# A change to a kernel

A Trainium2 kernel in raw Bass. Each change is traced through the code before it is run; then its result is given, and at the end why.

## The inputs

From the reference program:

~~~python
D_MODEL = 1024
BATCH = 1
SEQ = 512
DEPTH = 2
GRID_W = 64
MIX_WIDTH = 2 * D_MODEL
FOURIER_WIDTH = MIX_WIDTH // 2
N_FOURIER_GROUPS = 4
FOURIER_GROUP = FOURIER_WIDTH // N_FOURIER_GROUPS
ATTN_WIDTH = MIX_WIDTH - FOURIER_WIDTH
HEAD_DIM = 128
N_Q_HEADS = ATTN_WIDTH // HEAD_DIM
N_KV_HEADS = 2
Q_PER_KV = N_Q_HEADS // N_KV_HEADS
KV_WIDTH = N_KV_HEADS * HEAD_DIM
Q_BLOCK = 128
ROPE_THETA = 10000.0
ROPE_AXIS_DIM = HEAD_DIM // 2
RNN_WIDTH = MIX_WIDTH
N_RNN_BLOCKS = 16
RNN_BLOCK = RNN_WIDTH // N_RNN_BLOCKS
CONV_WIDTH = 4
CONV_LEFT = 2
RG_LRU_C = 8.0
NORM_EPS = 1e-6
EVEN_IN_WIDTH = 2 * FOURIER_WIDTH + ATTN_WIDTH + 2 * KV_WIDTH + ATTN_WIDTH
EVEN_SPLITS = (FOURIER_WIDTH,
               2 * FOURIER_WIDTH,
               2 * FOURIER_WIDTH + ATTN_WIDTH,
               2 * FOURIER_WIDTH + ATTN_WIDTH + KV_WIDTH,
               2 * FOURIER_WIDTH + ATTN_WIDTH + 2 * KV_WIDTH)
DEPTH_2 = 1
CHUNK = 64
EPS = 1e-6
GDN_HEADS = 8
GDN_DK = 128
def setup_inputs(seed=0):
    out = dict(first_inputs(seed))
    for name, value in second_inputs(seed + 1).items():
        if name != "x":
            out[name + "_2"] = value
    return out
def setup_inputs(seed=0):
    import zlib
    import numpy as np
    out = dict(_drawn_inputs(seed))
    spreads = {}
    factors = {'q_gain': 8.0,
     'k_gain': 4.675,
     'gate_a_b': 8.0,
     'gate_x_b': 5.785,
     'gdn_out_norm_w_2': 3.96,
     'hgrn_out_norm_w_2': 2.722,
     'norm_xattn_w_2': 5.196,
     'norm_mem_w_2': 5.15,
     'router_group_b_2': 64.0,
     'router_expert_b_2': 30.743,
     'final_norm_w_2': 7.628,
     'norm_ffn_w_2': 8.0}
    for name, (base, spread) in spreads.items():
        noise = np.random.default_rng([zlib.crc32(name.encode()), seed]).standard_normal(out[name].shape)
        drawn = base * np.exp(spread * noise) if base else spread * noise
        out[name] = jnp.asarray(drawn.astype(out[name].dtype))
    for name, factor in factors.items():
        out[name] = (out[name] * factor).astype(out[name].dtype)
    return out
~~~

## The kernel

This version passes the check below. Parts that the changes do not touch are left out, as marked.

~~~python
from contextlib import ExitStack
import numpy as np
import concourse.bass as bass
from concourse import mybir
F32 = mybir.dt.float32
F32R = mybir.dt.float32r
I32 = mybir.dt.int32
U32 = mybir.dt.uint32
ACT = mybir.ActivationFunctionType
ALU = mybir.AluOpType
AX = mybir.AxisListType
P = 128
SEQ = 512
NT = SEQ // P
D = 1024
KD = D // P
HD = 128
# ... lines 18 to 20 left out
NQ, NKV = 8, 2
RNN = 2048
RB = RNN // P
BATCH = 4
HEADS = 8
QC = 64
MEM = 256
XH, XD = 4, 256
# ... lines 29 to 31 left out
BLK = 64
NRB = SEQ // BLK
OVER = 2 * SEQ // BLK - 1
# ... lines 35 to 50 left out
    col = (s % grid_w).astype(np.float32)[:, None] * inv[None, :]
# ... lines 52 to 75 left out
def build(nc, io):
    ctx = ExitStack()
    sems = {}
    REUSED = {
# ... lines 80 to 88 left out
        "h_q": ("g_R4", 2 * HEADS),
# ... lines 90 to 96 stand in the diff
        "xa_sc": ("at_sc", NQ * NT),
        "xa_tr": ("at_tr", NQ * NT),
# ... lines 99 to 146 left out
    def after(name, n):
        return sem(name), (REUSED[name][1] + n if name in REUSED else n)
    def sem(name):
        if name in REUSED:
            name = REUSED[name][0]
        if name not in sems:
            sems[name] = ctx.enter_context(nc.semaphore(name))
        return sems[name]
# ... lines 155 to 169 left out
    def view(name, region, shape, dtype=F32, at=0):
        return nc.alloc_sbuf_tensor_at(name, shape, dtype, offset=regions + region * REG + at)
    masks = place("masks", [P, 13, P])
    ident, m_le, m_gt, m_addT, m_addS = (masks[:, k] for k in range(5))
# ... lines 174 to 184 left out
    psum = [ctx.enter_context(nc.psum_tensor(f"bank{b}", [P, 512], F32)) for b in range(8)]
# ... lines 186 to 190 left out
    units, panels = [], []
    split_of = []
    def unit(src, split=True):
# ... lines 194 to 201 left out
    def panel(srcs, evac, nj=4):
        us = [unit(s) for s in srcs]
        for u in us[:-1]:
            used_total[0] += 1
            u["free"] = ("unit_used", used_total[0])
        p = dict(units=[u["split"] for u in us], evac=evac, nj=nj, done=done_total[0], at=evac_total[evac])
        done_total[0] += nj
        evac_total[evac] += nj
        us[-1]["free"] = ("panel_done", done_total[0])
        panels.append(p)
        return len(panels) - 1
    def wcol(w, c0, k0=0, rows=D):
        return [w[k:k + 512, c0:c0 + 512].rearrange("(k p) n -> p k n", p=P) for k in range(k0, k0 + rows, 512)]
# ... lines 215 to 219 left out
    pn = {}
# ... lines 221 to 240 left out
    pn["i"] = [panel(wcol(w2, C2[3] + c), "A") for c in (0, 512)]
    pn["og_b"] = [panel(wcol(w2, C2[4] + c), "A") for c in (0, 512)]
# ... lines 243 to 251 stand in the diff
    xs = view("xs", 3, [P, NT, D])
# ... lines 253 to 278 left out
    qkvT = view("qkvT", 3, [P, 3 * HEADS, SEQ])
# ... lines 280 to 283 left out
    gs = [[view(f"gs{e}_{k}", 0, [P, 2, P], at=8192 * e + 1024 * k) for k in range(8)] for e in range(2)]
    nm16 = [view(f"nm16_{e}", 0, [P, 2, 2, P], at=8192 * e + 3072) for e in range(2)]
    nm2 = [view(f"nm2_{e}", 0, [P, 2, 2, P], at=8192 * e + 5120) for e in range(2)]
    u_tok = view("u_tok", 6, [P, NT, HEADS, P])
# ... lines 288 to 291 left out
    y_hi, y_lo = view("y_hi", 4, [P, KD, SEQ], F32R), view("y_lo", 5, [P, KD, SEQ], F32R)
# ... lines 293 to 299 stand in the diff
    hexp = view("hexp", 5, [P, HEADS, SEQ])
# ... lines 301 to 304 left out
    mem_tok, mem_xs = view("mem_tok", 5, [P, MEM // P, D]), view("mem_xs", 5, [P, MEM // P, D], at=8192)
    memT_hi, memT_lo = view("memT_hi", 6, [P, KD, MEM], F32R), view("memT_lo", 6, [P, KD, MEM], F32R, at=8192)
# ... lines 307 to 313 stand in the diff
    zeros = nc.alloc_sbuf_tensor_at("zeros", [P, P], F32, offset=rope_at + 3200)
# ... lines 315 to 358 left out
    y_rows = view("y_rows", 6, [BLK, D], at=4096)
    picked = [view(f"picked{t}", 1 + t // 2, [P, 2, D], at=8192 * (t % 2)) for t in range(NT)]
    last_gain = view("last_gain", 4, [P, D])
    G_EVEN, G_ODD, G_MIX, G_X, G_MEM, CONV_B, LB, LAM = 0, 8, 16, 24, 32, 40, 56, 72
    CONV_W, GATE_AB, GATE_XB, CONV2 = PAR1, PAR1 + 64, PAR1 + 96, PAR2
    SS, RS, DECAY, HALF, LBC, OML, ST, SUMS = 0, 4, 8, 40, 72, 80, 96, 136
    T0, T1, T2, T3 = 200, 232, 264, 296
    ABC, GG, BETA, NBETA, CUM, ECUM, EREST, SB, ELAST, L2, DEC8 = 328, 392, 424, 456, 488, 520, 552, 584, 616, 648, 712
    qk_gain = small[:, ABC:ABC + 2 * HD].rearrange("p (k d) -> p k d", d=HD)
    def col(c, n=1):
        return small[:, c:c + n]
    def pcol(c, n=1):
        return par[:, c:c + n]
    def f32(ap):
        return ap.bitcast(F32)
    class Chain:
# ... lines 375 to 379 left out
        def wait(self):
            self.eng.wait_ge(self.sem, self.n)
        def link(self, ins):
            self(ins)
            self.wait()
# ... lines 385 to 394 stand in the diff
    block = ctx.enter_context(nc.Block())
# ... lines 396 to 408 left out
                sp.dma_start(raw[s][:], u["src"]).then_inc(sem(f"raw_in{s}"), 16)
# ... lines 410 to 483 left out
        rows = OVER * BLK // 10
# ... lines 485 to 497 left out
        pool.wait_ge(sem("norm_rows"), rows_at["final"] + NT)
# ... lines 499 to 503 left out
                pool.wait_ge(sem("g_M"), 2 * (2 * h + e) + 2)
# ... lines 505 to 511 left out
                part(e, nm16[e][:, 0], 3).then_inc(sem("g_M128"), 1)
# ... lines 513 to 521 left out
        pool.wait_ge(sem("norm_rows"), rows_at["ffn"] + NT)
# ... lines 523 to 547 left out
            pool.wait_ge(sem("norm_rows"), rows_at["last"] + t + 1)
# ... lines 549 to 551 left out
    def _(pe):
        stage_n = [0]
        def stage(wait=True):
            stage_n[0] += 1
            if wait:
                together(pe, stage_n[0])
        def gemm(ps, act_in, feature, ntok=SEQ):
            for p in ps:
                pan = panels[p]
                if p >= 2:
                    old = panels[p - 2]
                    pe.wait_ge(sem("evac_act" if old["evac"] == "A" else "evac_dve"), old["at"] + old["nj"])
                for ui, m in enumerate(pan["units"]):
                    pe.wait_ge(sem("lo_done"), m + 1)
                    last_unit = ui == len(pan["units"]) - 1
                    wh, wl = w_hi[m % SPL], w_lo[m % SPL]
                    for j in range(pan["nj"]):
                        for k in range(4):
                            kk = 4 * ui + k
                            ah, al = act_in(kk)
                            first, last = kk == 0, last_unit and k == 3
                            if feature:
                                js = slice(j * P, j * P + P)
                                pairs = [(wh[:, k, js], ah), (wl[:, k, js], ah), (wh[:, k, js], al)]
                                out = psum[4 * (p % 2) + j][:, 0:ntok]
                            else:
                                js = slice(j * P, j * P + P)
                                pairs = [(ah[:, js], wh[:, k]), (ah[:, js], wl[:, k]), (al[:, js], wh[:, k])]
                                out = psum[4 * (p % 2) + j][:]
                            for x, (st, mv) in enumerate(pairs):
                                mm = pe.matmul(out, st, mv, start=first and x == 0, stop=last and x == 2)
                        if last_unit:
# ... lines 584 to 596 stand in the diff
        pe.wait_ge(sem("masks_in"), 32)
# ... lines 598 to 602 left out
        pe.wait_ge(sem("norm_lo"), feat_at["even"] + KD)
# ... lines 604 to 627 left out
        pe.wait_ge(sem("evac_act"), old["at"] + old["nj"])
# ... lines 629 to 637 left out
        stage(wait=False)
# ... lines 639 to 688 left out
        pe.wait_ge(sem("norm_lo"), feat_at["odd"] + KD)
# ... lines 690 to 703 left out
        stage(wait=False)
# ... lines 705 to 711 left out
        pe.wait_ge(sem("norm_lo"), feat_at["mix"] + KD)
        gemm(pn["qkv2"], hT, True)
        pe.wait_ge(sem("ab_lo"), 1)
        last = panels[pn["qkv2"][-1]]
        pe.wait_ge(sem("evac_dve"), last["at"] + last["nj"])
# ... lines 717 to 742 left out
        EE = (0, 1)
        def bank(e, b):
            return psum[4 * e + b]
        def two(e, b, at, f, inc=None):
            for c in range(2):
                mm = pe.matmul(bank(e, b)[:, at + c * P:at + c * P + P], *f(c), start=True, stop=True)
            if inc:
                mm.then_inc(sem(inc), 1)
        def two_T(e, b, at, f, inc=None):
            for c in range(2):
# ... lines 753 to 770 stand in the diff
            for e in EE:
# ... lines 772 to 786 left out
            for e in EE:
                pe.wait_ge(sem("g_8"), g(e) + 1)
# ... lines 789 to 795 stand in the diff
                    pe.wait_ge(sem(("g_R8", "g_J0", "g_J1")[lv]), g(e) + 1)
# ... lines 797 to 813 stand in the diff
# ... lines 814 to 833 left out
            if t < NT - 1:
                for h in range(HEADS):
                    mm = pe.matmul(psum[4 + h // 4][:, (h % 4) * P:(h % 4) * P + P], qkvT[:, 2 * HEADS + h, ts], vnew[:, h],
                                   start=True, stop=True)
# ... lines 838 to 857 stand in the diff
        gemm(pn["q"], hT, True)
        gemm(pn["i"], hT, False)
        last = panels[pn["i"][-1]]
        pe.wait_ge(sem("evac_act"), last["at"] + last["nj"])
        for h in range(HEADS):
            pe.wait_ge(*after("h_kd", h + 1))
            for t in range(NT):
                tr = pe.transpose(psum[h][:, t * P:t * P + P], forget[:, h, t * P:t * P + P], ident)
            tr.then_inc(sem("h_kdT"), 1)
# ... lines 867 to 873 left out
        for t in range(NT):
# ... lines 875 to 883 left out
            for h in range(HEADS):
# ... lines 885 to 895 left out
                if h % 4 == 3:
# ... lines 897 to 945 stand in the diff
# ... lines 946 to 949 left out
        for t in range(NT):
            pe.wait_ge(sem("norm_rows"), rows_at["ffn"] + t + 1)
            for f in range(KD):
                tr = pe.transpose(psum[f][:, t * P:t * P + P], xs[:, t, f * P:f * P + P], ident)
# ... lines 954 to 1041 left out
    def _(act):
        stage_n = [0]
        next_hi = [0]
        def stage(wait=True):
            stage_n[0] += 1
            act.activation(mark_a[0:1, 0:1], mark_a[0:1, 1:2], ACT.Copy).then_inc(sem("act_stage"), 1)
            if wait:
                together(act, stage_n[0])
# ... lines 1050 to 1058 left out
        def gemm(ps, evac, ahead=SPL):
            for x, p in enumerate(ps):
                m0 = panels[p]["units"][0]
                hi_to(m0 + 2)
                if x and evac:
                    read(ps[x - 1], x - 1, evac)
                hi_to(m0 + len(panels[p]["units"]))
            if ahead:
                hi_to(next_hi[0] + 1)
            if evac:
                read(ps[-1], len(ps) - 1, evac)
            hi_to(panels[ps[-1]]["units"][-1] + 1 + ahead)
        def read(p, x, evac):
            for j in range(panels[p]["nj"]):
                act.wait_ge(sem("panel_done"), panels[p]["done"] + j + 1)
                ins = evac(x, j, psum[4 * (p % 2) + j])
                if panels[p]["evac"] == "A":
# ... lines 1076 to 1091 stand in the diff
            act.activation(pcol(c, n), psum[k][:, 0:n], ACT.Copy).then_inc(sem("par_done"), 1)
        act.wait_ge(sem("lam_abs"), 1)
        act.activation(col(T1, 32), col(T0, 32), ACT.Exp, scale=-1.0).then_inc(sem("lam_exp"), 1)
# ... lines 1095 to 1122 left out
        stage(wait=False)
# ... lines 1124 to 1193 left out
        stage(wait=False)
# ... lines 1195 to 1197 left out
        act.wait_ge(sem("norm_rows"), rows_at["final"] + NT)
# ... lines 1199 to 1203 left out
            act.wait_ge(sem("evac_dve"), last["at"] + last["nj"])
# ... lines 1205 to 1224 left out
        act.activation(col(T1, 32), col(T1, 32), ACT.Exp, scale=-1.0).then_inc(sem("g_act"), 1)
# ... lines 1226 to 1228 left out
        act.activation(col(ECUM, 32), psum[0][:, 0:32], ACT.Exp).then_inc(sem("g_ecum"), 1)
        act.activation(col(EREST, 32), psum[1][:, 0:32], ACT.Exp).then_inc(sem("g_ecum"), 1)
        EE = (0, 1)
# ... lines 1232 to 1247 stand in the diff
            for e in EE:
# ... lines 1249 to 1251 left out
            for e in EE:
                act.wait_ge(sem("g_R4"), g(e) + 1)
                act.activation(nm2[e][:, 0], gbank(e, 3, 256), ACT.Copy).then_inc(sem("g_8"), 1)
            for lv in range(3):
# ... lines 1256 to 1265 stand in the diff
                act.wait_ge(*after("s_ope", 2 * t + hg + 1))
                act.activation(u_tok[:, t, 4 * hg:4 * hg + 4], psum[2 + hg][:].rearrange("p (h d) -> p h d", d=P),
                               ACT.Copy).then_inc(sem("s_o"), 1)
        def branch(b, w_panels):
            act.wait_ge(sem("o_var"), 1 + (1 if b == "b" else 0))
# ... lines 1271 to 1281 stand in the diff
        gemm(pn["f"], to(lambda x, j: forget[:, 4 * x + j], ACT.Sigmoid))
        gemm(pn["q"], to(lambda x, j: hqT[:, 4 * x + j], ACT.Copy, scale=HD ** -0.5))
# ... lines 1284 to 1292 left out
        for h in H8:
            act.wait_ge(*after("h_q", h + 1))
            act.activation(hexp[:, h], hcum[:, h], ACT.Exp, scale=-1.0).then_inc(sem("h_en"), 1)
        for h in H8:
# ... lines 1297 to 1303 stand in the diff
            for hg in range(2):
                act.wait_ge(*after("hs_ope", 2 * t + hg + 1))
                act.activation(hintra[:, t, 4 * hg:4 * hg + 4], psum[4 + 2 * (t % 2) + hg][:].rearrange("p (h d) -> p h d", d=P),
                               ACT.Copy).then_inc(sem("hs_o"), 1)
# ... lines 1308 to 1323 stand in the diff
            h, t = i // NT, i % NT
# ... lines 1325 to 1346 stand in the diff
        gemm(pn["xo"], None)
# ... lines 1348 to 1435 left out
    def _(dve):
        own = Chain(dve, "dve_own")
        stage_n = [0]
        next_lo = [0]
        def stage(wait=True):
            stage_n[0] += 1
            dve.memset(mark_d[0:1, 0:1], 0.0).then_inc(sem("dve_stage"), 1)
            if wait:
                together(dve, stage_n[0])
# ... lines 1445 to 1451 left out
        def gemm(ps, evac, ahead=SPL):
            for x, p in enumerate(ps):
                m0 = panels[p]["units"][0]
                lo_to(m0 + 2)
                if x and evac:
                    read(ps[x - 1], x - 1, evac)
                lo_to(m0 + len(panels[p]["units"]))
            if ahead:
                lo_to(next_lo[0] + 1)
            if evac:
                read(ps[-1], len(ps) - 1, evac)
            lo_to(panels[ps[-1]]["units"][-1] + 1 + ahead)
        def read(p, x, evac):
            for j in range(panels[p]["nj"]):
                dve.wait_ge(sem("panel_done"), panels[p]["done"] + j + 1)
                evac(x, j, psum[4 * (p % 2) + j]).then_inc(sem("evac_dve"), 1)
        def add_to(dst):
            def evac(x, j, bank):
# ... lines 1470 to 1476 stand in the diff
            dve.wait_ge(sem("norm_std"), norm_at[name] + 1)
            own.link(dve.reciprocal(col(RS, nt), col(RS, nt)))
            for t in range(nt):
                if gain is None:
                    ins = dve.tensor_scalar(out[:, t], src[:, t], col(RS + t), None, ALU.mult)
# ... lines 1482 to 1492 stand in the diff
            own.link(dve.tensor_tensor(e, e, tmp, ALU.mult))
# ... lines 1494 to 1537 left out
        last = panels[pn["qkv"][-1]]
        dve.wait_ge(sem("evac_act"), last["at"] + last["nj"])
# ... lines 1540 to 1635 left out
        stage(wait=False)
# ... lines 1637 to 1640 left out
        dve.wait_ge(sem("norm_rows"), rows_at["final"] + NT)
# ... lines 1642 to 1659 left out
        def th(c):
            return col(c, 32).rearrange("p (t h) -> p t h", h=HEADS)
# ... lines 1662 to 1683 left out
        EE = (0, 1)
        def gbank(e, b, at=0):
# ... lines 1686 to 1710 stand in the diff
                q = qkvT[:, h, cs(e)].rearrange("p (c j) -> p c j", j=P)
                dve.tensor_tensor(q, q, gs[e][0][:], ALU.mult).then_inc(sem("g_qdec"), 1)
# ... lines 1713 to 1723 left out
            grow("g_R4pe", 3, "g_R4")
# ... lines 1725 to 1737 stand in the diff
# ... lines 1738 to 1758 left out
        def branch(b, w_panels):
# ... lines 1760 to 1769 left out
            own.wait()
            for t in range(NT):
# ... lines 1772 to 1785 stand in the diff
                def evac(x, j, bank):
                    f = 4 * x + j
# ... lines 1788 to 1793 stand in the diff
# ... lines 1794 to 1797 left out
        last = panels[pn["q"][-1]]
        dve.wait_ge(sem("evac_act"), last["at"] + last["nj"])
# ... lines 1800 to 1809 left out
        for h in H8:
# ... lines 1811 to 1815 left out
            own.wait()
            dve.tensor_tensor(cum, col(T0 + 8 * h, 8).unsqueeze(2).to_broadcast([P, SEQ // QC, QC]), cum, ALU.subtract).then_inc(sem("h_d"), 1)
# ... lines 1818 to 1824 stand in the diff
                              m_hgrn.unsqueeze(1).to_broadcast([P, NT, P]), ALU.mult)
# ... lines 1826 to 1840 left out
# ... lines 1841 to 1877 stand in the diff
# ... lines 1878 to 1947 left out
        for dst, of in ((eid, iota[:, 0:NE]), (first, start[:])):
# ... lines 1949 to 2033 left out
    io = {name: nc.dram_tensor(name, a.shape, mybir.dt.from_np(a.dtype), kind="ExternalInput").ap()
          for name, a in arrays.items()}
# ... lines 2036 to 2039 left out
~~~

## The check

Each version is built for the chip and then run in the instruction-level simulator with its race detector on. The run must end, and the outputs must be finite and agree with the reference within bounds. A version can fail by a data race, a semaphore race, a deadlock, NaN or inf, wrong values, a read of memory that it has not written, or a refusal by the build. The simulator fills memory that was never written with NaN and refuses most reads of bytes that still belong to an earlier tile.

## Change 1, to the kernel above

~~~diff
--- before.py
+++ after.py
@@ -90,7 +90,6 @@
         "h_d": ("g_R8", 2 * HEADS),
         "h_kd": ("g_J0", 2 * HEADS),
         "hs_S": ("g_J1", 2 * HEADS),
-        "h_kdT": ("g_row", 2 * HEADS),
         "h_in": ("g_gram", 2 * HEADS),
         "hs_kv": ("g_qk", 2 * HEADS),
         "hs_ope": ("g_NT", 2 * HEADS),
@@ -243,9 +242,9 @@
     pn["gate_b"] = [panel(wcol(w2, C2[6] + c), "A") for c in (0, 512)]
     pn["br_b"] = [panel(wcol(io["w_branch_b_2"][0], c), "D") for c in (0, 512)]
     pn["mix_out"] = [panel(wcol(io["w_out_2"][0], c), "D") for c in (0, 512)]
-    pn["xq"] = [panel(wcol(io["xattn_wq_2"][0], c), "A") for c in (0, 512)]
     pn["xk"] = [panel(wcol(io["xattn_wkv_2"][0], c), "A") for c in (0, 512)]
     pn["xv"] = [panel(wcol(io["xattn_wkv_2"][0], D + c), "A", nj=MEM // P) for c in (0, 512)]
+    pn["xq"] = [panel(wcol(io["xattn_wq_2"][0], c), "A") for c in (0, 512)]
     pn["xo"] = [panel(wcol(io["xattn_wo_2"][0], c), "D") for c in (0, 512)]
     resid = view("resid", 0, [P, NT, D])
     hT_hi, hT_lo = view("hT_hi", 1, [P, KD, SEQ], F32R), view("hT_lo", 2, [P, KD, SEQ], F32R)
@@ -293,7 +292,7 @@
     osq = {"a": view("osq_a", 0, [P, HEADS, P]), "b": view("osq_b", 6, [P, HEADS, P])}
     merged = view("merged", 7, [P, KD, SEQ])
     gate_b = view("gate_b", 6, [P, KD, SEQ])
-    mg_hi, mg_lo = view("mg_hi", 3, [P, KD, SEQ], F32R), view("mg_lo", 4, [P, KD, SEQ], F32R)
+    mg_hi, mg_lo = view("mg_hi", 3, [P, KD, SEQ], F32R), view("mg_lo", 1, [P, KD, SEQ], F32R)
     forget = view("forget", 0, [P, HEADS, SEQ])
     hqT = view("hqT", 3, [P, HEADS, SEQ])
     hv = view("hv", 4, [P, NT, D])
@@ -307,7 +306,7 @@
     xqT, xkT = view("xqT", 3, [P, KD, SEQ]), view("xkT", 4, [P, KD, MEM])
     xv = view("xv", 4, [P, MEM // P, D], at=8192)
     xpT = [view(f"xpT{b}", 7, [P, MEM // P, SEQ], at=4096 * b) for b in range(2)]
-    xprobs = [view(f"xprobs{b}", 7, [P, MEM], at=8192 + 1024 * b) for b in range(2)]
+    xprobs = [view(f"xprobs{b}", 7, [P, MEM], at=8192 + 1024 * b) for b in range(4)]
     xo_hi, xo_lo = view("xo_hi", 5, [P, KD, SEQ], F32R), view("xo_lo", 6, [P, KD, SEQ], F32R)
     scan_mask = nc.alloc_sbuf_tensor_at("scan_mask", [P, SEQ], F32, offset=rope_at)
     out_norm = nc.alloc_sbuf_tensor_at("out_norm", [P, 2, HD], F32, offset=rope_at + 2048)
@@ -385,10 +384,12 @@
     unit_free = {u["split"]: u["free"] for u in units if u["split"] is not None}
     rows_at, norm_at, feat_at = {}, {}, {}
     r = n = f = 0
-    for name, tiles, features in (("even", NT, KD), ("odd", NT, KD), ("final", NT, 0), ("mix", NT, KD), ("x", NT, KD),
-                                  ("mem", MEM // P, KD), ("ffn", NT, 0), ("last", NT, 0)):
+    for name, tiles, features in (("even", NT, KD), ("odd", NT, KD), ("final", NT, 0), ("mix", NT, KD), ("mem", MEM // P, KD),
+                                  ("x", NT, KD), ("ffn", NT, 0), ("last", NT, 0)):
         rows_at[name], norm_at[name], feat_at[name] = r, n, f
         r, n, f = r + tiles, n + 1, f + features
+    def mem_bank(f):
+        return psum[4 * (pn["xk"][0] % 2) + f // 2][:, (f % 2) * MEM:(f % 2) * MEM + MEM]
     def together(eng, k):
         eng.wait_ge(sem("act_stage"), k)
         eng.wait_ge(sem("dve_stage"), k)
@@ -584,13 +585,12 @@
                             mm.then_inc(sem("panel_done"), 1)
                     if not last_unit:
                         mm.then_inc(sem("unit_used"), 1)
-        def norm(name, nt=NT):
-            for t in range(nt):
+        def norm(name):
+            for t in range(NT):
                 pe.wait_ge(sem("norm_rows"), rows_at[name] + t + 1)
                 for f in range(KD):
-                    src = mem_xs if name == "mem" else xs
-                    tr = pe.transpose(psum[f][:, t * P:t * P + P], src[:, t, f * P:f * P + P], ident)
-                    if t == nt - 1:
+                    tr = pe.transpose(psum[f][:, t * P:t * P + P], xs[:, t, f * P:f * P + P], ident)
+                    if t == NT - 1:
                         tr.then_inc(sem("norm_T"), 1)
         def hT(k):
             return hT_hi[:, k], hT_lo[:, k]
@@ -753,18 +753,21 @@
                 mm = pe.transpose(bank(e, b)[:, at + c * P:at + c * P + P], f(c), ident)
             if inc:
                 mm.then_inc(sem(inc), 1)
+        def tile(h, f, e, c):
+            t = 2 * e + c
+            return qkvT[:, f * HEADS + h, t * P:t * P + P]
+        def rows_gram(h):
+            for e in EE:
+                two(e, 0, 0, lambda c: (col(GG + (2 * e + c) * HEADS + h).to_broadcast([P, P]), m_le))
+                two(e, 0, 256, lambda c: (tile(h, 1, e, c), tile(h, 1, e, c)), "g_gram")
+        def keys_queries(h):
+            for e in EE:
+                two(e, 2, 0, lambda c: (tile(h, 1, e, c), tile(h, 0, e, c)), "g_qk")
+        rows_gram(0)
+        keys_queries(0)
         for h in range(HEADS):
             def g(e):
                 return 2 * h + e
-            def tile(f, e, c):
-                t = 2 * e + c
-                return qkvT[:, f * HEADS + h, t * P:t * P + P]
-            for e in EE:
-                if h:
-                    pe.wait_ge(sem("g_uw"), 2 * (g(e) - 2) + 2)
-                two(e, 0, 0, lambda c: (col(GG + (2 * e + c) * HEADS + h).to_broadcast([P, P]), m_le), "g_row")
-                two(e, 1, 0, lambda c: (tile(1, e, c), tile(1, e, c)), "g_gram")
-                two(e, 2, 0, lambda c: (tile(1, e, c), tile(0, e, c)), "g_qk")
             for e in EE:
                 pe.wait_ge(sem("g_M"), 2 * g(e) + 2)
                 two_T(e, 3, 0, lambda c: gs[e][2][:, c], "g_NT")
@@ -789,7 +792,6 @@
                 pe.wait_ge(sem("g_R4"), g(e) + 1)
                 two(e, 0, 0, lambda c: (nm2[e][:, 0, c], gs[e][7][:, c]), "g_R8pe")
             for lv in range(3):
-                off = (gs, gs, nm16)[lv]
                 b1, b2 = ((1, 2), (3, 0), (1, 2))[lv]
                 for e in EE:
                     o = (gs[e][0], gs[e][1], nm16[e][:, 0])[lv]
@@ -797,17 +799,23 @@
                     pe.wait_ge(sem(("g_M32", "g_M64", "g_M128")[lv]), g(e) + 1)
                     two_T(e, b1, 0, lambda c: gs[e][7][:, c])
                     two(e, b1, 256, lambda c: (o[:, c], gs[e][7][:, c]), f"g_TYpe{lv}")
+                if lv == 2 and h + 1 < HEADS:
+                    rows_gram(h + 1)
                 for e in EE:
                     pe.wait_ge(sem(f"g_TY{lv}"), g(e) + 1)
                     two(e, b2, 0, lambda c: (nm2[e][:, 0, c], nm2[e][:, 1, c]), f"g_Jpe{lv}")
             for e in EE:
-                two_T(e, 3, 0, lambda c: tile(1, e, c))
-                two_T(e, 3, 256, lambda c: tile(2, e, c), "g_kvT")
+                two_T(e, 3, 0, lambda c: tile(h, 1, e, c))
+                two_T(e, 3, 256, lambda c: tile(h, 2, e, c), "g_kvT")
             for e in EE:
                 pe.wait_ge(sem("g_J2"), g(e) + 1)
                 pe.wait_ge(sem("g_kv"), g(e) + 1)
-                two(e, 0, 0, lambda c: (gs[e][7][:, c], nm2[e][:, 1, c]))
-                two(e, 0, 256, lambda c: (nm2[e][:, 0, c], gs[e][7][:, c]), "g_uwpe")
+                two(e, 1, 0, lambda c: (gs[e][7][:, c], nm2[e][:, 1, c]))
+                two(e, 1, 256, lambda c: (nm2[e][:, 0, c], gs[e][7][:, c]), "g_uwpe")
+            if h + 1 < HEADS:
+                keys_queries(h + 1)
+                for e in EE:
+                    pe.wait_ge(sem("g_uw"), 2 * g(e) + 2)
         stage()
         for t in range(NT):
             s_in = gstate[t % 2]
@@ -838,20 +846,25 @@
                     if h % 4 == 3:
                         mm.then_inc(sem("s_ds"), 1)
         def branch(b, w_panels):
-            last = panels[pn["gate_" + b][-1]]
-            pe.wait_ge(sem("evac_act"), last["at"] + last["nj"])
             o = u_tok[:].rearrange("p t h d -> p t (h d)") if b == "a" else hintra[:].rearrange("p t h d -> p t (h d)")
-            for t in range(NT):
-                pe.wait_ge(sem("y_rows"), t + 1 + (NT if b == "b" else 0))
-                for f in range(KD):
-                    tr = pe.transpose(psum[f][:, t * P:t * P + P], o[:, t, f * P:f * P + P], ident)
-                    if t == NT - 1:
-                        tr.then_inc(sem("y_T"), 1)
+            gate = pn["gate_" + b]
+            gemm(gate[0:1], hT, True)
+            for half in range(2):
+                last = panels[(pn["og_" + b] + gate)[1 + half]]
+                pe.wait_ge(sem("evac_act"), last["at"] + last["nj"])
+                for t in range(NT):
+                    pe.wait_ge(sem("y_rows"), t + 1 + (NT if b == "b" else 0))
+                    for f in range(4):
+                        c = (4 * half + f) * P
+                        tr = pe.transpose(psum[4 * (gate[1 - half] % 2) + f][:, t * P:t * P + P], o[:, t, c:c + P], ident)
+                        if t == NT - 1:
+                            tr.then_inc(sem("y_T"), 1)
+            pe.wait_ge(sem("y_lo"), 4 + (KD if b == "b" else 0))
+            gemm(gate[1:2], hT, True)
             pe.wait_ge(sem("y_lo"), KD + (KD if b == "b" else 0))
             gemm(w_panels, lambda k: (y_hi[:, k], y_lo[:, k]), True)
         stage()
         gemm(pn["og_a"], hT, False)
-        gemm(pn["gate_a"], hT, True)
         branch("a", pn["br_a"])
         stage()
         gemm(pn["f"], hT, True)
@@ -897,49 +910,61 @@
                     mm.then_inc(sem("hs_ope"), 1)
         stage()
         gemm(pn["og_b"], hT, False)
-        gemm(pn["gate_b"], hT, True)
         branch("b", pn["br_b"])
         stage()
-        pe.wait_ge(*after("mg_lo", 2))
-        gemm(pn["mix_out"], lambda k: (mg_hi[:, k], mg_lo[:, k]), False)
-        stage()
-        norm("x")
-        pe.wait_ge(sem("norm_lo"), feat_at["x"] + KD)
-        norm("mem", MEM // P)
+        def merged_in(k):
+            if k % 4 == 0:
+                pe.wait_ge(*after("mg_lo", k // 4 + 1))
+            return mg_hi[:, k], mg_lo[:, k]
+        gemm(pn["mix_out"], merged_in, False)
+        stage(wait=False)
+        last = panels[pn["mix_out"][0]]
+        pe.wait_ge(sem("evac_dve"), last["at"] + last["nj"])
+        for t in range(MEM // P):
+            pe.wait_ge(sem("norm_rows"), rows_at["mem"] + t + 1)
+            for f in range(KD):
+                tr = pe.transpose(mem_bank(f)[:, t * P:t * P + P], mem_xs[:, t, f * P:f * P + P], ident)
+                if t == MEM // P - 1:
+                    tr.then_inc(sem("norm_T"), 1)
         pe.wait_ge(sem("norm_lo"), feat_at["mem"] + KD)
         def memT(k):
             return memT_hi[:, k], memT_lo[:, k]
-        gemm(pn["xq"], hT, True)
         gemm(pn["xk"], memT, True, MEM)
         gemm(pn["xv"], memT, False)
+        last = panels[pn["xv"][-1]]
+        pe.wait_ge(sem("evac_act"), last["at"] + last["nj"])
+        norm("x")
+        pe.wait_ge(sem("norm_lo"), feat_at["x"] + KD)
+        gemm(pn["xq"], hT, True)
         stage()
         n_x = XH * NT
         def xscores(i):
             h, t = i // NT, i % NT
-            if i >= 2:
-                pe.wait_ge(*after("xa_exp", i - 1))
+            if i >= 4:
+                pe.wait_ge(*after("xa_exp", i - 3))
             for c in range(2):
-                mm = pe.matmul(psum[i % 2][:, 0:MEM], xqT[:, 2 * h + c, t * P:t * P + P], xkT[:, 2 * h + c],
+                mm = pe.matmul(psum[i % 4][:, 0:MEM], xqT[:, 2 * h + c, t * P:t * P + P], xkT[:, 2 * h + c],
                                start=c == 0, stop=c == 1)
             mm.then_inc(sem("xa_sc"), 1)
         def xattend(h):
             pe.wait_ge(*after("xa_pT", NT * (h + 1)))
-            if h >= 2:
-                pe.wait_ge(*after("xa_lo", 2 * (h - 2) + 2))
+            if h:
+                pe.wait_ge(*after("xa_lo", 2 * h))
             for c in range(2):
                 for m in range(MEM // P):
-                    mm = pe.matmul(psum[4 + 2 * (h % 2) + c][:], xv[:, m, h * XD + c * P:h * XD + c * P + P], xpT[h % 2][:, m],
+                    mm = pe.matmul(psum[6 + c][:], xv[:, m, h * XD + c * P:h * XD + c * P + P], xpT[h % 2][:, m],
                                    start=m == 0, stop=m == MEM // P - 1)
                 mm.then_inc(sem("xa_av"), 1)
-        xscores(0)
+        for i in range(3):
+            xscores(i)
         for i in range(n_x):
-            if i + 1 < n_x:
-                xscores(i + 1)
+            if i + 3 < n_x:
+                xscores(i + 3)
             pe.wait_ge(*after("xa_norm", i + 1))
             if i >= 2:
                 pe.wait_ge(*after("xa_pT", i - 1))
             for m in range(MEM // P):
-                tr = pe.transpose(psum[2 + i % 2][:, m * P:m * P + P], xprobs[i % 2][:, m * P:m * P + P], ident)
+                tr = pe.transpose(psum[4 + i % 2][:, m * P:m * P + P], xprobs[i % 4][:, m * P:m * P + P], ident)
             tr.then_inc(sem("xa_tr"), 1)
             if i % NT == 1 and i >= NT:
                 xattend(i // NT - 1)
@@ -1076,16 +1101,21 @@
                     ins.then_inc(sem("evac_act"), 1)
         def to(dst, func=ACT.Copy, **kw):
             return lambda x, j, bank: act.activation(dst(x, j), bank[:], func, **kw)
-        def norm(name, src, g, hi, nt=NT):
+        def norm_rows(name, src, nt=NT):
             for t in range(nt):
                 act.activation((mem_xs if name == "mem" else xs)[:, t], src[:, t], ACT.Square,
                                accum_out=col(SS + t)).then_inc(sem("norm_ss"), 1)
             act.wait_ge(sem("norm_var"), norm_at[name] + 1)
             act.activation(col(RS, nt), col(SS, nt), ACT.Sqrt).then_inc(sem("norm_std"), 1)
+        def norm_T(name, g, hi, nt=NT):
+            for f in range(KD):
+                act.wait_ge(sem("norm_T"), feat_at[name] + (f | 1 if name == "mem" else f) + 1)
+                bank = mem_bank(f) if name == "mem" else psum[f][:]
+                act.activation(hi[:, f], bank, ACT.Copy, scale=pcol(g + f)).then_inc(sem("norm_hi"), 1)
+        def norm(name, src, g, hi):
+            norm_rows(name, src)
             if hi is not None:
-                for f in range(KD):
-                    act.wait_ge(sem("norm_T"), feat_at[name] + f + 1)
-                    act.activation(hi[:, f], psum[f][:, 0:nt * P], ACT.Copy, scale=pcol(g + f)).then_inc(sem("norm_hi"), 1)
+                norm_T(name, g, hi)
         hi_to(2)
         for k, (n, c) in enumerate(((104, 0), (128, PAR1), (96, PAR2))):
             act.wait_ge(sem("par_T"), k + 1)
@@ -1232,16 +1262,20 @@
         def gbank(e, b, at=0, n=256):
             return psum[4 * e + b][:, at:at + n].rearrange("p (x c j) -> p x c j", c=2, j=P) if n == 512 \
                 else psum[4 * e + b][:, at:at + n].rearrange("p (c j) -> p c j", j=P)
+        def exp_rows(h):
+            for e in EE:
+                act.wait_ge(sem("g_gram"), 2 * h + e + 1)
+                act.activation(gs[e][0][:], gbank(e, 0), ACT.Exp).then_inc(sem("g_EB"), 1)
+        def decays(h):
+            for e in EE:
+                act.wait_ge(sem("g_D"), 2 * (2 * h + e) + 2)
+                act.activation(gs[e][2][:], gs[e][2][:], ACT.Exp, scale=-1.0).then_inc(sem("g_dec"), 1)
+                act.activation(gs[e][1][:], gs[e][1][:], ACT.Exp).then_inc(sem("g_dec"), 1)
+        exp_rows(0)
+        decays(0)
         for h in range(HEADS):
             def g(e):
                 return 2 * h + e
-            for e in EE:
-                act.wait_ge(sem("g_row"), g(e) + 1)
-                act.activation(gs[e][0][:], gbank(e, 0), ACT.Exp).then_inc(sem("g_EB"), 1)
-            for e in EE:
-                act.wait_ge(sem("g_D"), 2 * g(e) + 2)
-                act.activation(gs[e][2][:], gs[e][2][:], ACT.Exp, scale=-1.0).then_inc(sem("g_dec"), 1)
-                act.activation(gs[e][1][:], gs[e][1][:], ACT.Exp).then_inc(sem("g_dec"), 1)
             for e in EE:
                 act.wait_ge(sem("g_2pe"), g(e) + 1)
                 act.activation(nm2[e][:], gbank(e, 0, 0, 512), ACT.Copy).then_inc(sem("g_2"), 1)
@@ -1256,10 +1290,13 @@
                 for e in EE:
                     act.wait_ge(sem(f"g_TYpe{lv}"), g(e) + 1)
                     act.activation(nm2[e][:], gbank(e, (1, 3, 1)[lv], 0, 512), ACT.Copy).then_inc(sem(f"g_TY{lv}"), 1)
+            if h + 1 < HEADS:
+                exp_rows(h + 1)
+                decays(h + 1)
             for e in EE:
                 act.wait_ge(sem("g_uwpe"), g(e) + 1)
-                act.activation(u_tok[:, 2 * e:2 * e + 2, h], gbank(e, 0), ACT.Copy).then_inc(sem("g_uw"), 1)
-                act.activation(qkvT[:, HEADS + h, 256 * e:256 * e + 256], psum[4 * e][:, 256:512], ACT.Copy).then_inc(sem("g_uw"), 1)
+                act.activation(u_tok[:, 2 * e:2 * e + 2, h], gbank(e, 1), ACT.Copy).then_inc(sem("g_uw"), 1)
+                act.activation(qkvT[:, HEADS + h, 256 * e:256 * e + 256], psum[4 * e + 1][:, 256:512], ACT.Copy).then_inc(sem("g_uw"), 1)
         stage()
         for t in range(NT):
             for hg in range(2):
@@ -1271,11 +1308,18 @@
             act.activation(col(ST, 32), col(ST, 32), ACT.Sqrt).then_inc(sem("o_std"), 1)
             gemm(pn["og_" + b], to(lambda x, j: og[:, j, x * 512:x * 512 + 512], ACT.Silu))
             dst = merged if b == "a" else gate_b
-            gemm(pn["gate_" + b], to(lambda x, j: dst[:, 4 * x + j], ACT.Sigmoid))
+            gate = pn["gate_" + b]
+            gemm(gate[0:1], to(lambda x, j: dst[:, j], ACT.Sigmoid))
             for f in range(KD):
                 act.wait_ge(sem("y_T"), f + 1 + (KD if b == "b" else 0))
-                act.activation(y_hi[:, f], psum[f][:], ACT.Copy).then_inc(sem("y_hi"), 1)
+                act.activation(y_hi[:, f], psum[4 * (gate[1 - f // 4] % 2) + f % 4][:], ACT.Copy).then_inc(sem("y_hi"), 1)
+            gemm(gate[1:2], to(lambda x, j: dst[:, 4 + j], ACT.Sigmoid))
             gemm(w_panels, None)
+            if b == "b":
+                last = panels[w_panels[0]]
+                for k in range(2):
+                    act.wait_ge(sem("evac_dve"), last["at"] + 4 * k + 4)
+                    act.activation(mg_hi[:, 4 * k:4 * k + 4], merged[:, 4 * k:4 * k + 4], ACT.Copy).then_inc(sem("mg_hi"), 1)
         stage()
         branch("a", pn["br_a"])
         stage()
@@ -1297,7 +1341,7 @@
             act.wait_ge(*after("h_d", h + 1))
             act.activation(hcum[:, h], hcum[:, h], ACT.Exp).then_inc(sem("h_ed"), 1)
         for h in H8:
-            act.wait_ge(*after("h_kdT", h + 1))
+            act.wait_ge(sem("h_kdT"), h + 1)
             act.activation(hkd[:, h], psum[h][:].rearrange("p (t d) -> p t d", d=P), ACT.Copy).then_inc(sem("h_kdev"), 1)
         stage()
         for t in range(NT):
@@ -1308,16 +1352,18 @@
         stage()
         branch("b", pn["br_b"])
         stage()
-        for k in range(2):
-            act.activation(mg_hi[:, 4 * k:4 * k + 4], merged[:, 4 * k:4 * k + 4], ACT.Copy).then_inc(sem("mg_hi"), 1)
+        act.wait_ge(*after("mem_in", 16))
+        norm_rows("mem", mem_tok, MEM // P)
         gemm(pn["mix_out"], None)
-        stage()
-        norm("x", resid, G_X, hT_hi)
-        act.wait_ge(*after("mem_in", 16))
-        norm("mem", mem_tok, G_MEM, memT_hi, MEM // P)
-        gemm(pn["xq"], to(lambda x, j: xqT[:, 4 * x + j]))
+        stage(wait=False)
+        norm_T("mem", G_MEM, memT_hi, MEM // P)
+        last = panels[pn["mix_out"][-1]]
+        act.wait_ge(sem("evac_dve"), last["at"] + last["nj"])
+        norm_rows("x", resid)
         gemm(pn["xk"], lambda x, j, bank: act.activation(xkT[:, 4 * x + j], bank[:, 0:MEM], ACT.Copy))
         gemm(pn["xv"], to(lambda x, j: xv[:, j, x * 512:x * 512 + 512]))
+        norm_T("x", G_X, hT_hi)
+        gemm(pn["xq"], to(lambda x, j: xqT[:, 4 * x + j]))
         stage()
         n_x = XH * NT
         def xevac(i):
@@ -1325,22 +1371,23 @@
             act.wait_ge(*after("xa_tr", i + 1))
             if h >= 2:
                 act.wait_ge(*after("xa_av", 2 * (h - 2) + 2))
-            act.activation(xpT[h % 2][:, :, t * P:t * P + P], psum[2 + i % 2][:, 0:MEM].rearrange("p (k s) -> p k s", s=P),
+            act.activation(xpT[h % 2][:, :, t * P:t * P + P], psum[4 + i % 2][:, 0:MEM].rearrange("p (k s) -> p k s", s=P),
                            ACT.Copy).then_inc(sem("xa_pT"), 1)
         def xhead_hi(h):
             for c in range(2):
                 act.wait_ge(*after("xa_av", 2 * h + c + 1))
-                act.activation(xo_hi[:, 2 * h + c], psum[4 + 2 * (h % 2) + c][:], ACT.Copy).then_inc(sem("xa_hi"), 1)
+                act.activation(xo_hi[:, 2 * h + c], psum[6 + c][:], ACT.Copy).then_inc(sem("xa_hi"), 1)
         for i in range(n_x):
             act.wait_ge(*after("xa_max", i + 1))
+            if i >= 4:
+                act.wait_ge(*after("xa_tr", i - 3))
+            act.activation(xprobs[i % 4][:], psum[i % 4][:, 0:MEM], ACT.Exp, bias=col(T0 + i), scale=XD ** -0.5,
+                           accum_out=col(SUMS + i)).then_inc(sem("xa_exp"), 1)
             if i >= 2:
-                act.wait_ge(*after("xa_tr", i - 1))
-            act.activation(xprobs[i % 2][:], psum[i % 2][:, 0:MEM], ACT.Exp, bias=col(T0 + i), scale=XD ** -0.5,
-                           accum_out=col(SUMS + i)).then_inc(sem("xa_exp"), 1)
-            if i:
-                xevac(i - 1)
+                xevac(i - 2)
             if i % NT == 3 and i >= NT:
                 xhead_hi(i // NT - 1)
+        xevac(n_x - 2)
         xevac(n_x - 1)
         xhead_hi(XH - 1)
         stage()
@@ -1470,7 +1517,7 @@
                 d = dst[:, j, x * 512:x * 512 + 512]
                 return dve.tensor_tensor(d, bank[:], d, ALU.add)
             return evac
-        def norm(name, src, g, hi, lo, nt=NT, rows=None, gain=None):
+        def norm_rows(name, src, nt=NT, rows=None, gain=None):
             out = rows if rows is not None else (mem_xs if name == "mem" else xs)
             dve.wait_ge(sem("norm_ss"), rows_at[name] + nt)
             dve.tensor_scalar(col(SS, nt), col(SS, nt), 1.0 / D, EPS, ALU.mult, ALU.add).then_inc(sem("norm_var"), 1)
@@ -1482,11 +1529,15 @@
                 else:
                     ins = dve.scalar_tensor_tensor(out[:, t], src[:, t], col(RS + t), gain[:], ALU.mult, ALU.mult)
                 ins.then_inc(sem("norm_rows"), 1)
+        def norm_T(name, g, hi, lo, nt=NT):
+            for f in range(KD):
+                dve.wait_ge(sem("norm_hi"), feat_at[name] + (f | 1 if name == "mem" else f) + 1)
+                bank = mem_bank(f) if name == "mem" else psum[f][:]
+                dve.scalar_tensor_tensor(lo[:, f], bank, pcol(g + f), f32(hi[:, f]), ALU.mult, ALU.subtract).then_inc(sem("norm_lo"), 1)
+        def norm(name, src, g, hi, lo, **kw):
+            norm_rows(name, src, **kw)
             if hi is not None:
-                for f in range(KD):
-                    dve.wait_ge(sem("norm_hi"), feat_at[name] + f + 1)
-                    dve.scalar_tensor_tensor(lo[:, f], psum[f][:, 0:nt * P], pcol(g + f), f32(hi[:, f]),
-                                             ALU.mult, ALU.subtract).then_inc(sem("norm_lo"), 1)
+                norm_T(name, g, hi, lo)
         def softplus(z, e, out, tmp, n):
             own.link(dve.tensor_scalar(tmp, e, 2.0, None, ALU.add))
             own.link(dve.reciprocal(tmp, tmp))
@@ -1686,25 +1737,31 @@
             return psum[4 * e + b][:, at:at + 256].rearrange("p (c j) -> p c j", j=P)
         def mask2(m):
             return m.unsqueeze(1).to_broadcast([P, 2, P])
+        def per_tok(h, c, e):
+            return th(c)[:, 2 * e:2 * e + 2, h:h + 1].to_broadcast([P, 2, P])
+        def exponents(h):
+            for e in EE:
+                diff = nm16[e][:, 1]
+                dve.wait_ge(sem("g_EB"), 2 * h + e + 1)
+                if h:
+                    dve.wait_ge(sem("g_M128"), 2 * h + e - 1)
+                own.link(dve.tensor_tensor(diff, gbank(e, 0), per_tok(h, CUM, e), ALU.subtract))
+                dve.tensor_tensor(gs[e][2][:], diff, mask2(m_addS), ALU.add).then_inc(sem("g_D"), 1)
+                dve.tensor_tensor(gs[e][1][:], diff, mask2(m_addT), ALU.add).then_inc(sem("g_D"), 1)
+                own(dve.tensor_copy(th(ELAST)[:, 2 * e:2 * e + 2, h:h + 1], gs[e][0][:, :, P - 1:P]))
+        def scaled_gram(h):
+            for e in EE:
+                dve.wait_ge(sem("g_dec"), 2 * (2 * h + e) + 2)
+                for c in range(2):
+                    dve.scalar_tensor_tensor(gs[e][2][:, c], gbank(e, 0, 256)[:, c], col(NBETA + (2 * e + c) * HEADS + h),
+                                             gs[e][2][:, c], ALU.mult, ALU.mult).then_inc(sem("g_M"), 1)
+        exponents(0)
+        scaled_gram(0)
         for h in range(HEADS):
             def g(e):
                 return 2 * h + e
-            def per_tok(c, e):
-                return col(c, 32).rearrange("p (t h) -> p t h", h=HEADS)[:, 2 * e:2 * e + 2, h:h + 1].to_broadcast([P, 2, P])
             def cs(e):
                 return slice(256 * e, 256 * e + 256)
-            for e in EE:
-                dve.wait_ge(sem("g_EB"), g(e) + 1)
-                own.link(dve.tensor_tensor(gs[e][7][:], gbank(e, 0), per_tok(CUM, e), ALU.subtract))
-                dve.tensor_tensor(gs[e][2][:], gs[e][7][:], mask2(m_addS), ALU.add).then_inc(sem("g_D"), 1)
-                dve.tensor_tensor(gs[e][1][:], gs[e][7][:], mask2(m_addT), ALU.add).then_inc(sem("g_D"), 1)
-                own(dve.tensor_copy(th(ELAST)[:, 2 * e:2 * e + 2, h:h + 1], gs[e][0][:, :, P - 1:P]))
-            for e in EE:
-                dve.wait_ge(sem("g_dec"), 2 * g(e) + 2)
-                dve.wait_ge(sem("g_gram"), g(e) + 1)
-                for c in range(2):
-                    dve.scalar_tensor_tensor(gs[e][2][:, c], gbank(e, 1)[:, c], col(NBETA + (2 * e + c) * HEADS + h),
-                                             gs[e][2][:, c], ALU.mult, ALU.mult).then_inc(sem("g_M"), 1)
             for e in EE:
                 dve.wait_ge(sem("g_qk"), g(e) + 1)
                 own(dve.tensor_tensor(intraT[:, h, 2 * e:2 * e + 2], gbank(e, 2), gs[e][1][:], ALU.mult))
@@ -1725,13 +1782,17 @@
             grow("g_R8pe", 0, "g_R8")
             grow("g_Jpe0", 2, "g_J0")
             grow("g_Jpe1", 0, "g_J1")
+            if h + 1 < HEADS:
+                exponents(h + 1)
             grow("g_Jpe2", 2, "g_J2")
             for e in EE:
                 dve.wait_ge(sem("g_kvT"), g(e) + 1)
-                own(dve.tensor_tensor(nm2[e][:, 0], gbank(e, 3), per_tok(SB, e), ALU.mult))
+                own(dve.tensor_tensor(nm2[e][:, 0], gbank(e, 3), per_tok(h, SB, e), ALU.mult))
                 vs = qkvT[:, 2 * HEADS + h, cs(e)].rearrange("p (c j) -> p c j", j=P)
-                own(dve.tensor_tensor(vs, gbank(e, 3), per_tok(EREST, e), ALU.mult))
-                dve.tensor_tensor(nm2[e][:, 1], gbank(e, 3, 256), per_tok(BETA, e), ALU.mult).then_inc(sem("g_kv"), 1)
+                own(dve.tensor_tensor(vs, gbank(e, 3), per_tok(h, EREST, e), ALU.mult))
+                dve.tensor_tensor(nm2[e][:, 1], gbank(e, 3, 256), per_tok(h, BETA, e), ALU.mult).then_inc(sem("g_kv"), 1)
+            if h + 1 < HEADS:
+                scaled_gram(h + 1)
         stage()
         for t in range(NT):
             s_in, s_out = gstate[t % 2], gstate[(t + 1) % 2]
@@ -1772,14 +1833,16 @@
                 own(dve.tensor_tensor(o[:, t], o[:, t], w, ALU.mult))
             own.wait()
             gemm(pn["og_" + b], None)
-            gemm(pn["gate_" + b], None)
             last = panels[pn["og_" + b][-1]]
             dve.wait_ge(sem("evac_act"), last["at"] + last["nj"])
             for t in range(NT):
                 dve.tensor_tensor(o[:, t], o[:, t], og[:, t].rearrange("p (h d) -> p h d", d=HD), ALU.mult).then_inc(sem("y_rows"), 1)
+            gate = pn["gate_" + b]
+            gemm(gate[0:1], None)
             for f in range(KD):
                 dve.wait_ge(sem("y_hi"), f + 1 + (KD if b == "b" else 0))
-                dve.tensor_tensor(y_lo[:, f], psum[f][:], f32(y_hi[:, f]), ALU.subtract).then_inc(sem("y_lo"), 1)
+                dve.tensor_tensor(y_lo[:, f], psum[4 * (gate[1 - f // 4] % 2) + f % 4][:], f32(y_hi[:, f]), ALU.subtract).then_inc(sem("y_lo"), 1)
+            gemm(gate[1:2], None)
             if b == "a":
                 gemm(w_panels, lambda x, j, bank: dve.tensor_tensor(merged[:, 4 * x + j], bank[:], merged[:, 4 * x + j], ALU.mult))
             else:
@@ -1788,6 +1851,10 @@
                     own.link(dve.tensor_tensor(gate_b[:, f], bank[:], gate_b[:, f], ALU.mult))
                     return dve.tensor_tensor(merged[:, f], merged[:, f], gate_b[:, f], ALU.add)
                 gemm(w_panels, evac)
+                for k in range(2):
+                    dve.wait_ge(*after("mg_hi", k + 1))
+                    dve.tensor_tensor(mg_lo[:, 4 * k:4 * k + 4], merged[:, 4 * k:4 * k + 4], f32(mg_hi[:, 4 * k:4 * k + 4]),
+                                      ALU.subtract).then_inc(sem("mg_lo"), 1)
         stage()
         branch("a", pn["br_a"])
         stage()
@@ -1818,7 +1885,7 @@
         for h in H8:
             dve.wait_ge(*after("h_ed", h + 1))
             dve.tensor_tensor(forget[:, h], forget[:, h], hcum[:, h], ALU.mult).then_inc(sem("h_kd"), 1)
-        dve.wait_ge(*after("h_kdT", HEADS))
+        dve.wait_ge(sem("h_kdT"), HEADS)
         for h in H8:
             dve.wait_ge(*after("h_in", h + 1))
             dve.tensor_tensor(hintra[:, :, h], psum[h][:].rearrange("p (t j) -> p t j", j=P),
@@ -1841,37 +1908,36 @@
         stage()
         branch("b", pn["br_b"])
         stage()
-        for k in range(2):
-            dve.wait_ge(*after("mg_hi", k + 1))
-            dve.tensor_tensor(mg_lo[:, 4 * k:4 * k + 4], merged[:, 4 * k:4 * k + 4], f32(mg_hi[:, 4 * k:4 * k + 4]),
-                              ALU.subtract).then_inc(sem("mg_lo"), 1)
+        dve.wait_ge(*after("mem_in", 16))
+        norm_rows("mem", mem_tok, MEM // P)
         dve.wait_ge(sem("h_back"), 16)
         gemm(pn["mix_out"], add_to(resid))
-        stage()
-        norm("x", resid, G_X, hT_hi, hT_lo)
-        dve.wait_ge(*after("mem_in", 16))
-        norm("mem", mem_tok, G_MEM, memT_hi, memT_lo, MEM // P)
-        gemm(pn["xq"], None)
+        stage(wait=False)
+        norm_T("mem", G_MEM, memT_hi, memT_lo, MEM // P)
+        norm_rows("x", resid)
         gemm(pn["xk"], None)
         gemm(pn["xv"], None)
+        norm_T("x", G_X, hT_hi, hT_lo)
+        gemm(pn["xq"], None)
         stage()
         n_x = XH * NT
         def xrow_max(i):
             dve.wait_ge(*after("xa_sc", i + 1))
-            own.link(dve.tensor_reduce(col(T0 + i), psum[i % 2][:, 0:MEM], AX.X, ALU.max))
+            own.link(dve.tensor_reduce(col(T0 + i), psum[i % 4][:, 0:MEM], AX.X, ALU.max))
             dve.tensor_scalar(col(T0 + i), col(T0 + i), -XD ** -0.5, None, ALU.mult).then_inc(sem("xa_max"), 1)
         def xhead_lo(h):
             for c in range(2):
                 dve.wait_ge(*after("xa_hi", 2 * h + c + 1))
-                dve.tensor_tensor(xo_lo[:, 2 * h + c], psum[4 + 2 * (h % 2) + c][:], f32(xo_hi[:, 2 * h + c]),
+                dve.tensor_tensor(xo_lo[:, 2 * h + c], psum[6 + c][:], f32(xo_hi[:, 2 * h + c]),
                                   ALU.subtract).then_inc(sem("xa_lo"), 1)
         xrow_max(0)
+        xrow_max(1)
         for i in range(n_x):
-            if i + 1 < n_x:
-                xrow_max(i + 1)
+            if i + 2 < n_x:
+                xrow_max(i + 2)
             dve.wait_ge(*after("xa_exp", i + 1))
             own.link(dve.reciprocal(col(SUMS + i), col(SUMS + i)))
-            dve.tensor_scalar(xprobs[i % 2][:], xprobs[i % 2][:], col(SUMS + i), None, ALU.mult).then_inc(sem("xa_norm"), 1)
+            dve.tensor_scalar(xprobs[i % 4][:], xprobs[i % 4][:], col(SUMS + i), None, ALU.mult).then_inc(sem("xa_norm"), 1)
             if i % NT == 3 and i >= NT:
                 xhead_lo(i // NT - 1)
         xhead_lo(XH - 1)
~~~

### Trace

1. The hunks in order.
- `REUSED`: `h_kdT` gets its own semaphore; `g_row` is dropped.
- Panel order becomes xk, xv, xq.
- `mg_lo` moves from region 4 to region 1; `xprobs` grows to 4 slots in region 7.
- Norm counters put `mem` before `x`; `mem_bank(f)` packs two features per bank.
- PE: `rows_gram` (bank 0) and `keys_queries` (bank 2) are hoisted a head early, u/w moves to bank 1; `branch` splits the gate panels around the transposes; `merged_in`; mem transposes; attention on banks 0-3, 4-5, 6-7.
- ACT and DVE: matching `exp_rows`, `decays`, `exponents` (`diff` in `nm16[e][:, 1]`), `scaled_gram`, split norms, `mg_hi`/`mg_lo` inside branch b, deeper attention lag.

2. Is bank 0 free when `rows_gram(h + 1)` writes it? Its last use is `g_Jpe1` (`b2` = 0), read by `grow("g_Jpe1", 0, "g_J1")`. The lv = 2 loop waits `g_J1` at g(e)+1 for both e before `rows_gram`. All four matmuls use `start=True` on disjoint columns, so nothing accumulates. `g_gram` rides on the last matmul, and the Trainium skill, "PSUM — Partial Sum Buffer", states that matmuls complete in program order. ACT reads after `g_gram`, DVE after `g_EB`, and the gram half after `g_dec`, so no two engines meet in the bank. The removed `g_gram` wait on DVE is implied by g_gram, g_EB, g_D, g_dec.

3. The `gs` slots. `exp_rows(h + 1)` writes `gs[e][0]`, which PE last read as `o` at lv 0, before `g_gram`. `exponents` writes `gs[e][1]`, the `o` of lv 1, with the same cover. It writes `gs[e][2]`, on which Pool waits through `g_M`: the wait `2 * h + e - 1` is 1, 2 for head 1, 7, 8 for head 4 and 13, 14 for head 7, each the previous head's `g_M128` count. `diff` lies at byte 4096, which is slot 4, apart from `gs[e][7]` (7168) and `nm2` (5120 to 7167), which u/w still reads. It is written by `own.link` before both reads. The other users of slot 4 and Pool's other targets are in lines left out.

4. Banks 1 to 3. u/w writes bank 1 after PE waited `g_TY2`, ACT's copy of that bank. `keys_queries(h + 1)` writes bank 2 after `g_J2` for both e. The next head's `g_NT` writes bank 3 after `g_kv`. Bank 1 is reused only past `g_uw` at 2·g(e)+2 (2, 4 at h = 0; 26, 28 at h = 6); head 7 ends in `stage()`.

5. A cycle in the head loop? ACT needs `g_gram`, issued by PE before its `g_TY2` wait; then `g_D`, from DVE, which stands after `g_J1` and needs only `g_EB` and `g_M128`. `g_Jpe2` needs `g_TY2`, raised before `exp_rows`. Every wait points backwards.

6. `branch`, with panels og0, og1, gate0, gate1 consecutive. Half 0 waits for the og1 evacuation and fills the banks of parity gate1, which is the parity of og1. Half 1 waits for the gate0 evacuation and fills its banks. ACT and DVE index `gate[1 - f // 4]`: f = 0 gives gate1 banks, f = 7 gate0 bank 3, as on PE. `y_T` still counts 8 a branch. gate1 overwrites its banks after `y_lo` reaches 4 (12 for b), and br0 after 8 (16). `merged` 4 to 7 come from gate1, whose evacuation br1 awaits as panel p−2. DVE raises `y_rows` on og alone, before its `gemm(gate[0:1], None)`, so PE is never left waiting on its own later work. `hi_to`/`lo_to` are left out.

7. `mg_lo` in region 1 overlays `hT_hi`. Its last reader is the gate1 gemm; the write follows `mg_hi`, which follows `evac_dve` of br_b0, a later PE panel. `mg_hi` waits `at + 4` and `at + 8`, exactly the evacuations of br_b0 and br_b1 that finish `merged`. Region 4, `y_hi`, is untouched while br_b1 reads it. `merged_in` waits for 1 at k = 0 and 2 at k = 4. The `REUSED` entries of these two semaphores are left out.

8. The mem norm. ACT and DVE wait `mem_in` one stage earlier; the line that issues that DMA is left out. The increments of `norm_ss`, `norm_var`, `norm_std`, `norm_rows`, `norm_T`, `norm_hi`, `norm_lo` come mem first, then x, on all three engines, as the new table says. xk0 is mix_out0 + 2, so `mem_bank` uses the mix_out0 banks, and PE waits their `evac_dve`. Two features share a bank: can ACT read while PE writes? For f = 0 ACT waits feat+2, so both transposes of that bank are done; DVE waits `norm_hi` at feat+2, after both ACT reads; f = 6, 7 wait feat+8. xk0 starts after `norm_lo` at feat+8. The collision is shut out on both pairs.

9. The x norm. `xs` overlays `mg_hi`; ACT squares into it after `evac_dve` of mix_out1, which also completes `resid`. `SS` is rewritten after ACT waited `norm_T` of mem, downstream of the mem Sqrt; `RS` after `norm_var` of x, with the mem rows long consumed by the transposes. `norm("x")` fills all 8 banks after the xv1 count of `evac_act`, which includes xk and xv0. `hT_hi` overwrites `mg_lo` after mix_out; `xqT` overwrites `xs` after the transposes. The dropped barrier is replaced at each place.

10. Attention. `xprobs` ends at 8192 + 4096 = 12288 bytes, under the 16384 that `merged` takes. `xscores(4)` waits `xa_exp` 1, the Exp of trip 0 on bank 0; `xscores(15)` waits 12, trip 11 on bank 3. Exp(i) waits `xa_tr` i−3, the transpose of trip i−4 from the same slot. The transpose of trip i waits `xa_pT` i−1, which is `xevac(i - 2)`, issued in ACT trip i, needing only transpose i−2. `xattend(0)` at i = 5 needs `xa_pT` 4, already awaited. `xattend(1)` at i = 9 needs `xa_lo` 2, from DVE trip 7, whose `xrow_max(9)` has its scores from PE trip 6. That wait also frees banks 6 and 7. The tail adds `xevac(14)` and `xevac(15)`, giving 16.

11. `h_kdT` now starts at 0 and both waiters use h+1 and `HEADS`; one semaphore replaces `g_row`. New operands are fp32 PSUM reads on ACT and DVE, one PSUM input each.

12. No printed line yields a fault. The riskiest new access is the early write of `gs[e][2]` and `diff` in `exponents(h + 1)`, closed by `dve.wait_ge(sem("g_M128"), 2 * h + e - 1)` with the `g_EB` wait. The remaining doubt lies in Pool's targets and the `mem_in` issue point. The version is expected to pass.

Verdict before the run: it passes the check (chance of passing: 72 in 100).

### Result

The version passed the check.

## Why change 1 passed

A near version failed with a data race:

~~~text
PsumBankConflict: PSUM bank conflict (core 0): Activation READ(bank4) and the earlier PE WRITE(bank4) both use PSUM bank 4, partitions 0-31, and nothing orders them: the earlier instruction is PE instruction #6831 and engine Activation is only synchronized with PE instructions through #6830.
Prior Instruction I-8937 :  PE Matmult out=[dt.float32@bank4_set+384:[[512, 128], [1, 128]]] in=[dt.float32@masks_57_set:[[1664, 128], [1, 128]], dt.float32@mem_xs_152_set+1152:[[2048, 128], [1, 128]]] start_tensor_calc=True stop_tensor_calc=True is_transpose=True tile_size=(128, 128) tile_position=(0, 0)  update:S[norm_T]++1
[cut]
~~~

From that version to this one:

~~~diff
--- before.py
+++ after.py
@@ -1110,5 +1110,5 @@
         def norm_T(name, g, hi, nt=NT):
             for f in range(KD):
-                act.wait_ge(sem("norm_T"), feat_at[name] + f + 1)
+                act.wait_ge(sem("norm_T"), feat_at[name] + (f | 1 if name == "mem" else f) + 1)
                 bank = mem_bank(f) if name == "mem" else psum[f][:]
                 act.activation(hi[:, f], bank, ACT.Copy, scale=pcol(g + f)).then_inc(sem("norm_hi"), 1)
@@ -1532,5 +1532,5 @@
         def norm_T(name, g, hi, lo, nt=NT):
             for f in range(KD):
-                dve.wait_ge(sem("norm_hi"), feat_at[name] + f + 1)
+                dve.wait_ge(sem("norm_hi"), feat_at[name] + (f | 1 if name == "mem" else f) + 1)
                 bank = mem_bank(f) if name == "mem" else psum[f][:]
                 dve.scalar_tensor_tensor(lo[:, f], bank, pcol(g + f), f32(hi[:, f]), ALU.mult, ALU.subtract).then_inc(sem("norm_lo"), 1)
~~~

The tightest place is the new `mem_bank(f)`. It picks the bank by `f // 2` and the columns by `(f % 2) * MEM`, so features 2k and 2k+1 share one bank. The Trainium skill, "PSUM — Partial Sum Buffer", states the rule: two engines in one bank and quadrant at once collide, even on disjoint columns and even read against read.

PE raises `norm_T` once per feature on the last token tile. The wait `(f | 1 if name == "mem" else f) + 1` holds ACT's read of f = 0 until feat+2, when both features of the bank are written. The same term on `norm_hi` keeps DVE out until both ACT reads are done.

The near version waited `feat_at[name] + f + 1`. ACT then read feature 0 after one increment, synchronized through #6830. The message names #6831, a transpose into bank4 at +384 from `mem_xs` at +1152. That is f = 1, t = 1: 256 + 128 = 384 and 1024 + 128 = 1152. The earlier kernel needed no such term because each feature had `psum[f]` to itself. The ACT-against-DVE conflict without the second hunk is not run. On a chip the skill reports `PSUM_COLLISION` and wrong reads for such overlap; not run.

The trace in hindsight. Step 8 decided it: it asked whether ACT can read while PE writes a shared bank and closed both pairs with the feat+2 and feat+8 waits, the lines the near version lacks. The wait counts in the steps hold. Step 8 says both transposes of a bank where it means both features; four transposes write each bank. Step 10 is wrong that `xevac(i - 2)` needs only transpose i−2: from head 2 on it also waits `xa_av` at `2 * (h - 2) + 2`, which `xattend(h - 2)` raises in an earlier PE trip, so no cycle follows. Step 12 ranked `exponents(h + 1)` as the riskiest access, while the near version failed at `mem_bank`. Steps 3, 6, 7 and 8 rested on left-out lines: Pool's targets and slot 4, `hi_to`/`lo_to`, the `REUSED` entries of `mg_hi` and `mg_lo`, and the `mem_in` issue point. Step 10 took the region size from `merged`, as `REG` is not printed. The pass settles these doubts for the simulator, not for the chip.

To carry over. When a change packs two outputs into one PSUM bank, check that each reader's wait counts up to the last write into the whole bank, and that a second reading engine waits for all of the first engine's reads of that bank.
